# A change to a kernel

A Trainium2 kernel in Tile. Each change is traced through the code before it is run; then its result is given, and at the end why.

## The inputs

From the reference program:

~~~python
D_MODEL = 1024
BATCH = 1
SEQ = 512
DEPTH = 1
CHUNK = 64
N_HEADS_A = 4
HEAD_DIM_A = 64
WIDTH_A = N_HEADS_A * 2 * HEAD_DIM_A
Q_BLOCK = 128
N_HEADS_B = 8
HEAD_DIM_B = 64
WIDTH_B = N_HEADS_B * HEAD_DIM_B
N_PREV_CHUNKS = 8
REL_CLIP = 128
IN_COLS = 3 * WIDTH_A + 3 * WIDTH_B + 2 * D_MODEL
N_EXPERTS = 32
TOP_K = 4
D_FF = 1024
SWIGLU_ALPHA = 1.702
SWIGLU_LIMIT = 7.0
EXPERT_BLOCK = 128
DEEPNORM_ALPHA = (2 * DEPTH) ** 0.25
DEEPNORM_BETA = (8 * DEPTH) ** -0.25
LN_EPS = 1e-5
HEAD_DIM = D_MODEL // 16
NSA_HEADS = 6
NSA_KV_GROUPS = 2
NSA_HPG = NSA_HEADS // NSA_KV_GROUPS
CMP_BLOCK = 32
CMP_STRIDE = 16
CMP_HIDDEN = 2 * HEAD_DIM
SLC_BLOCK = 64
SLC_TOPN = 16
WINDOW = 512
NSA_QBLOCK = 64
FORCE_BONUS = 1000.0
NEG_BIG = -1e30
LB_FLOOR = 1e-30
SB_HEADS = 4
SB_QBLOCK = 128
HG_HEADS = 6
HG_KDIM = HEAD_DIM
HG_VDIM = HEAD_DIM
HG_CHUNK = 64
NUM_BUCKETS = 32
MAX_DISTANCE = 128
D_NSA = NSA_HEADS * HEAD_DIM
D_KV = NSA_KV_GROUPS * HEAD_DIM
D_SB = SB_HEADS * HEAD_DIM
def setup_inputs(seed=0):
    out = dict(first_inputs(seed))
    for name, value in second_inputs(seed + 1).items():
        if name != "x":
            out[name + "_2"] = value
    return out
def setup_inputs(seed=0):
    import zlib
    import numpy as np
    out = dict(_drawn_inputs(seed))
    spreads = {}
    factors = {'b_gate': 8.0,
     'lambda_q1': 24.477,
     'lambda_k1': 3.869,
     'lambda_q2': 4.906,
     'lambda_k2': 6.718,
     'subln_w': 5.452,
     'rel_bias': 8.0,
     'w_branch_b': 3.459,
     'b_router': 8.0,
     'b_exp_in': 8.0,
     'b_exp_out': 8.0,
     'cmp_pos_2': 8.0,
     'w_ck1_2': 5.547,
     'w_ck2_2': 5.529,
     'hg_norm_w_2': 5.943,
     'rel_bias_2': 5.089,
     'ln_b_2': 2.667}
    for name, (base, spread) in spreads.items():
        noise = np.random.default_rng([zlib.crc32(name.encode()), seed]).standard_normal(out[name].shape)
        drawn = base * np.exp(spread * noise) if base else spread * noise
        out[name] = jnp.asarray(drawn.astype(out[name].dtype))
    for name, factor in factors.items():
        out[name] = (out[name] * factor).astype(out[name].dtype)
    return out
~~~

## The kernel

This version passes the check below. Parts that the changes do not touch are left out, as marked.

~~~python
from contextlib import ExitStack
import numpy as np
import concourse.bacc as bacc
import concourse.bass as bass
import concourse.mybir as mybir
import concourse.tile as tile
from concourse._compat import with_exitstack
from concourse.bass_utils import run_bass_kernel_spmd
F32 = mybir.dt.float32
FR = mybir.dt.float32r
BF = mybir.dt.bfloat16
I32 = mybir.dt.int32
U32 = mybir.dt.uint32
AF = mybir.ActivationFunctionType
OP = mybir.AluOpType
AX = mybir.AxisListType
NEG = -1.0e30
ALPHA = 2.0 ** 0.25
NS, NH = 17, 10
LL = 4, 2
CE = 20
LP = 1
HF, SF = 104, 85
GX = 12
OL, OS, OL2, OS2, OE = 1, 1, 3, 1, 26
PK = (0, 2)
GMAX = 7.0 * (1.0 + float(np.tanh(7.0 * 0.851)))
def f(ap):
    return ap.bitcast(F32)
def mix_in(main, fill, nm, nf):
    i = j = 0
    for _ in main:
        i += 1
        while j * nm < i * nf:
            j += 1
            if next(fill, 1):
                break
    for _ in fill:
        pass
class K:
    def __init__(self, tc, ctx, a, out, dbg):
        self.tc, self.nc, self.a, self.out, self.dbg = tc, tc.nc, a, out, dbg
        E = ctx.enter_context
        self.const = E(tc.tile_pool(name="const", bufs=1))
        self.S = E(tc.tile_pool(name="S", bufs=NS))
        self.W = E(tc.tile_pool(name="W", bufs=2))
        self.P = E(tc.tile_pool(name="P", bufs=2, space=bass.MemoryType.PSUM))
        self.D = E(tc.tile_pool(name="D", bufs=1, space=bass.MemoryType.DRAM))
        self.n = 0
        self.ws_init()
    def uid(self, s):
        self.n += 1
        return f"{s}_{self.n}"
    def slot(self, shape, dt=FR, name="s"):
        small = int(np.prod(shape[1:])) <= 1024
        return self.S.tile(shape, dt, name=self.uid(name), tag="H" if small else "S", bufs=NH if small else NS)
    def ps(self, shape, tag, bufs):
        return self.P.tile(shape, F32, name=self.uid(tag), tag=tag, bufs=bufs)
    def mm(self, shape=(128, 512)):
        return self.ps(list(shape), "mm", 4)
    def tp(self, shape=(128, 4, 128)):
        return self.ps(list(shape), "tp", 2)
    def sc(self, shape=(128, 512)):
        return self.ps(list(shape), "sc", 2)
    def w(self, shape, dt, tag, bufs=2):
        return self.W.tile(shape, dt, name=self.uid(tag), tag=tag, bufs=bufs)
    def mm3(self, out, l, r, start, stop, **kw):
        (lh, ll), (rh, rl) = l, r
        mm = self.nc.tensor.matmul
        mm(out, lh, rh, start=start, stop=False, **kw)
        mm(out, lh, rl, start=False, stop=False, **kw)
        mm(out, ll, rh, start=False, stop=stop, **kw)
    def mm3s(self, ops, start, stop):
        for x, y in ((0, 0), (0, 1), (1, 0)):
            for out, l, r in ops:
                self.nc.tensor.matmul(out, l[x], r[y], start=start and x == y, stop=stop and x == 1)
    def split(self, src, hi, lo, scale=1.0):
        nc = self.nc
        nc.scalar.activation(hi, src, AF.Copy, scale=scale)
        if scale == 1.0:
            nc.vector.tensor_tensor(lo, src, f(hi), op=OP.subtract)
        else:
            nc.vector.scalar_tensor_tensor(lo, src, scale, f(hi), op0=OP.mult, op1=OP.subtract)
    def ws_init(self):
        self.plan, self.raws, self.ready = [], [], []
        self.ws_ld = self.ws_sp = self.ws_used = 0
        self.look_l, self.look_s = 2, 1
        self.ws_cap = 1 << 30
    def ws_add(self, shape, *pieces):
        self.plan.append((shape, pieces))
    def ws_cols(self, w, c0, n):
        w3 = w.rearrange("(k p) c -> p k c", p=128)[:, :, c0:c0 + n]
        self.ws_add([128, w3.shape[1], n], (lambda r: r, w3))
# ... lines 94 to 111 left out
    def ws_get(self):
        i = self.ws_used
        self.ws_used += 1
        self.ws_pump(i + 1 + self.look_s + self.look_l, i + 1 + self.look_s)
        r = self.ready[i]
        self.ready[i] = None
        return r
    def gb(self, g, b):
        t = self.slot([128, 2, 1024], F32, "gb")
        for i, n in enumerate((g, b)):
            ap = self.a[n]
            self.nc.sync.dma_start(t[:, i, :], bass.AP(tensor=ap.tensor, offset=ap.offset, ap=[[0, 128], [1, 1024]]))
        return t[:, 0, :], t[:, 1, :]
    def consts(self):
        nc, c = self.nc, self.const
        t = self.w([128, 512], I32, "s")
        nc.gpsimd.iota(t[:, :128], pattern=[[1, 128]], base=0, channel_multiplier=-1)
        self.ident = c.tile([128, 128], F32, name="ident")
        nc.vector.tensor_scalar(self.ident, t[:, :128], 0.0, None, op0=OP.is_equal)
        self.ones = c.tile([128, 128], F32, name="ones")
        nc.vector.memset(self.ones, 1.0)
        self.eps = c.tile([128, 1], F32, name="eps")
        nc.vector.memset(self.eps, 1e-5)
        self.mhalf = c.tile([128, 8], F32, name="mhalf")
        nc.vector.memset(self.mhalf, -0.5)
    def dists(self):
        nc = self.nc
        self.dist = self.slot([128, 512], F32, "dist")
        t2 = self.w([128, 512], I32, "s")
        nc.gpsimd.iota(t2, pattern=[[1, 512]], base=-384, channel_multiplier=-1)
        nc.scalar.activation(self.dist, t2, AF.Abs)
    def ln(self, x, g, b, out, pool=1):
# ... lines 144 to 153 left out
        for i in range(2):
# ... lines 155 to 157 left out
            (nc.gpsimd if i < pool else nc.vector).tensor_tensor(out[:, sl], out[:, sl], b[:, sl], op=OP.add)
    def transp(self, src, i, hi, lo):
        nc = self.nc
        for g in range(2):
            tp = self.tp()
            for k in range(4):
                nc.tensor.transpose(tp[:, k, :], src[:, (4 * g + k) * 128:(4 * g + k + 1) * 128], self.ident)
            self.split(tp, hi[g][:, :, i * 128:(i + 1) * 128], lo[g][:, :, i * 128:(i + 1) * 128])
    def block1(self):
# ... lines 167 to 170 left out
        xT = [xs[i // 2][:, i % 2, :] for i in range(4)]
# ... lines 172 to 177 left out
        def gate_cols(n):
            jj, t, x = n // 4, n // 2 % 2, n % 2
            self.ws_cols(w_in, 3072 + t * 1024 + jj * 256 + 128 * x, 128)
# ... lines 181 to 205 left out
        hd = self.D.tile([512, 1024], F32, name="hd")
# ... lines 207 to 214 left out
        def proj_t(ps, w, c):
            for k in range(8):
                self.mm3(ps, (w[0][:, k, c:c + 128], w[1][:, k, c:c + 128]), rt(k), k == 0, k == 7)
                yield
# ... lines 219 to 240 left out
        def scores(qk, i, biases):
            kl = (i + 1) * 128
            sc = [self.sc() for _ in range(2)]
            q = slice(i * 128, i * 128 + 128)
            ps = [slice(0, 64), slice(64, 128)]
            self.mm3s([(sc[s][:, :kl], (qk[p, 0, 0, q], qk[p, 0, 1, q]), (qk[p, 1, 0, :kl], qk[p, 1, 1, :kl]))
                       for s, p in enumerate(ps)], True, True)
            return [self.softmax_exp(sc[s], kl, biases[s][:, 512 - kl:]) for s in range(2)]
        def attn_a(u):
            qk, vt = units.pop(u), vts.pop(u)
            slope = 2.0 ** (-8.0 * (u + 1) / 4)
            bias = self.w([128, 512], F32, "bias", 3)
            nc.gpsimd.tensor_scalar(bias, self.dist, slope, None, op0=OP.mult)
            nc.gpsimd.memset(bias[0:64, 448:512], -NEG)
            o = self.mm()
            aT = self.slot([128, 4, 512], F32, "aT")
            vc = slice((u % 2) * 128, (u % 2) * 128 + 128)
            def finish(i, p0):
                self.pT(p0, i, aT)
                yield
                self.pv(o, i, lambda kt: vt[:, kt, vc], aT)
            last = None
            for i in range(4):
                kl = (i + 1) * 128
                (p0, s0), (p1, s1) = scores(qk, i, (bias, bias))
                r = self.w([128, 2], F32, "rc", 4)
                nc.vector.reciprocal(r[:, 0:1], s0)
# ... lines 268 to 280 left out
            nc.tensor.matmul(ss, self.ones, sq, start=True, stop=True)
            nc.scalar.activation(sq, ss, AF.Sqrt, scale=1.0 / 128, bias=self.eps)
            rr = self.w([128, 512], F32, "p", 4)
            nc.vector.reciprocal(rr, sq)
            nc.vector.scalar_tensor_tensor(rr, o, sub, rr, op0=OP.mult, op1=OP.mult)
            self.split(rr, outT[0][0][u], outT[0][1][u])
        def attn_b(j):
            qk, vt = units.pop(j + 4), vts.pop(j + 4)
            o = [self.mm() for _ in range(2)]
            biases = []
            for s in range(2):
                hd = 2 * j + s
                bias = self.w([128, 512], F32, "bias", 3)
                nc.gpsimd.tensor_copy(bias[:, 0:256], nrb0[:, hd:hd + 1].to_broadcast([128, 256]))
                nc.scalar.dma_start(bias[:, 256:512], bass.AP(tensor=rbd.tensor, offset=rbd.offset + 384 * hd + 127,
                                                              ap=[[8 * 384 - 1, 128], [1, 256]]))
                nc.gpsimd.memset(bias[0:64, 448:512], -NEG)
                biases.append(bias)
            aTs = [self.slot([128, 4, 512], F32, "aT") for _ in range(2)]
            vc = slice((j % 2) * 128, (j % 2) * 128 + 128)
            def finish(i, ps):
                for s, p0 in enumerate(ps):
                    self.pT(p0, i, aTs[s])
                yield
                for s in range(2):
                    self.pv(o[s], i, lambda kt: vt[:, kt, vc], aTs[s])
                    yield
# ... lines 308 to 321 left out
            for s in range(2):
                hp = slice(64 * s, 64 * s + 64)
                self.split(o[s][hp], outT[1][0][j][hp], outT[1][1][j][hp])
        gts = {}
        def gate(n):
            jj, t, x = n // 4, n // 2 % 2, n % 2
            if n % 4 == 0:
                gts[jj] = self.slot([128, 2, 2, 512], F32, "gt")
            ps = self.mm()
            yield from proj_t(ps, self.ws_get(), 0)
            j = 8 * t + 2 * jj + x
            nc.scalar.activation(gts[jj][:, t, x, :], ps, AF.Tanh, scale=0.5, bias=hbg[:, j:j + 1])
        mTh = [self.slot([128, 4, 512], FR, "mTh") for _ in range(2)]
        mTl = [self.slot([128, 4, 512], FR, "mTl") for _ in range(2)]
        def branch(hf):
            for q in range(4):
# ... lines 338 to 342 left out
                for t in range(2):
                    ps = self.mm()
                    for k in range(4):
                        cs = slice(q % 2 * 128, q % 2 * 128 + 128)
                        self.mm3(ps, (wts[t][0][:, k, cs], wts[t][1][:, k, cs]),
                                 (outT[t][0][k], outT[t][1][k]), k == 0, k == 3)
                        yield
# ... lines 350 to 352 left out
                nc.vector.tensor_tensor(m[0], m[0], m[1], op=OP.add)
                self.split(m[0], mTh[hf][:, q, :], mTl[hf][:, q, :], scale=0.5)
        def fill(u):
            if u < 7:
                yield from unit_proj(u + 1)
            for n in range(u, GX if u == 7 else u + 1):
                yield from gate(n)
        first = unit_proj(0)
        for i in range(4):
            h = self.slot([128, 1024], F32, "h4")
            self.ln(xT[i], g, b, h, LP)
            nc.sync.dma_start(hd[i * 128:(i + 1) * 128, :], h)
            self.transp(h, i, hTh, hTl)
            for _ in range(4 * (i > 0) + 4 * (i == 3)):
                next(first)
        self.look_l, self.look_s = 2, 1
        for _ in first:
# ... lines 370 to 374 left out
        sub = c.tile([128, 1], F32, name="sub")
        nc.scalar.dma_start(sub, a["subln_w"].rearrange("(p o) -> p o", o=1))
        bgate = c.tile([128, 16], F32, name="bgate")
        nc.scalar.dma_start(bgate, a["b_gate"])
        lamj = self.w([128, 512], F32, "s")[:, :64]
        lams = c.tile([128, 4], F32, name="lams")
# ... lines 381 to 384 left out
        nlam = c.tile([128, 1], F32, name="nlam")
        nc.vector.scalar_tensor_tensor(nlam, lams[:, 1:2], -0.2, lams[:, 0:1], op0=OP.add, op1=OP.subtract)
        nc.vector.tensor_scalar(sub, sub, 0.8, None, op0=OP.mult)
        hbg = c.tile([128, 16], F32, name="hbg")
        nc.vector.tensor_scalar(hbg, bgate, 0.5, None, op0=OP.mult)
        for u in range(8):
            if u == 2:
                rbd = self.D.tile([128, 8, 384], F32, name="rbd")
                nrb0 = c.tile([128, 8], F32, name="nrb0")
                for hf in range(2):
# ... lines 395 to 401 left out
                    nc.vector.tensor_copy(nrb0[:, 4 * hf:4 * hf + 4], rb[:, :, 0])
            g = attn_a(u) if u < 4 else attn_b(u - 4)
            mix_in(g, fill(u), 8 if u < 4 else 16, (8 * (GX - 7) if u == 7 else 24 if u % 2 == 0 else 40))
        if self.dbg == "attn":
            for br in range(2):
                for k in range(4):
                    t = self.w([128, 512], F32, "p", 4)
                    nc.vector.tensor_tensor(t, f(outT[br][0][k]), f(outT[br][1][k]), op=OP.add)
                    nc.sync.dma_start(self.out[(br * 4 + k) * 128:(br * 4 + k + 1) * 128, :], t)
            return
        for hf in range(2):
# ... lines 413 to 418 left out
        if self.dbg == "merged":
            for k in range(8):
                t = self.w([128, 512], F32, "p", 4)
                nc.vector.tensor_tensor(t, f(mTh[k // 4][:, k % 4, :]), f(mTl[k // 4][:, k % 4, :]), op=OP.add)
                nc.sync.dma_start(self.out[k * 128:(k + 1) * 128, :], t)
            return
        self.look_l, self.look_s = OL, OS
        self.moe_consts()
        self.moe_bias()
        h1d = self.D.tile([512, 1024], F32, name="h1d")
        self.h1d = h1d
        def sink(i, h1):
            tk = slice(128 * i, 128 * i + 128)
            nc.scalar.dma_start(h1d[tk, :], h1)
            if self.dbg == "h1":
                nc.sync.dma_start(self.out[tk, :], h1)
            self.route(i, h1)
            nc.scalar.activation(self.acc[i // 2][:, i % 2, :], h1, AF.Copy, scale=ALPHA)
# ... lines 437 to 440 left out
        def w_in(e):
            for k in range(8):
                self.ws_add([128, 2048], (lambda r: r, a["w_exp_in"][e, k * 128:(k + 1) * 128, :]))
        def w_out(e):
            for k in range(4):
                self.ws_add([128, 2, 1024], (lambda r: r, a["w_exp_out"][e, k * 256:(k + 1) * 256, :]
                                             .rearrange("(k p) c -> p k c", p=128)))
# ... lines 448 to 454 left out
    def moe_consts(self):
# ... lines 456 to 458 left out
        self.br = c.tile([128, 32], F32, name="br")
        ap = a["b_router"]
        nc.scalar.dma_start(self.br, bass.AP(tensor=ap.tensor, offset=ap.offset, ap=[[0, 128], [1, 32]]))
        it = self.w([128, 512], I32, "s")
        nc.gpsimd.iota(it[:, :128], pattern=[[1, 128]], base=1, channel_multiplier=0)
        self.iota1 = c.tile([128, 128], F32, name="iota1")
        nc.vector.tensor_copy(self.iota1, it[:, :128])
        self.iota32 = c.tile([128, 32], F32, name="iota32")
        nc.vector.tensor_scalar(self.iota32, self.iota1[:, :32], -1.0, None, op0=OP.add)
        it = self.w([128, 512], I32, "s")
        nc.gpsimd.iota(it[:, :128], pattern=[[1, 128]], base=0, channel_multiplier=-1)
        self.tri = c.tile([128, 128], BF, name="tri")
        nc.vector.tensor_scalar(self.tri, it[:, :128], 0.0, None, op0=OP.is_gt)
        self.onesb = c.tile([128, 128], BF, name="onesb")
        nc.vector.memset(self.onesb, 1.0)
        self.pidx = c.tile([128, 1], F32, name="pidx")
        nc.vector.tensor_scalar(self.pidx, it[:, 0:1], -1.0, None, op0=OP.mult)
        self.pbig = c.tile([128, 1], F32, name="pbig")
        nc.vector.tensor_scalar(self.pbig, self.pidx, 65536.0, None, op0=OP.add)
        self.pidx1 = c.tile([128, 1], F32, name="pidx1")
        nc.vector.tensor_scalar(self.pidx1, self.pidx, 1.0, None, op0=OP.add)
        e64 = c.tile([64, 32], FR, name="e64")
        for i in range(2):
            sl = slice(32 * i, 32 * i + 32)
            nc.vector.tensor_copy(e64[sl, :], self.ident[sl, sl])
        self.e64 = e64
        self.selb = c.tile([128, 4, 32], BF, name="selb")
        self.posm = c.tile([128, 4, 32], F32, name="posm")
        self.V = c.tile([128, 4, 32, 4], BF, name="V")
# ... lines 488 to 490 left out
        self.gk = c.tile([128, 4, 4], F32, name="gk")
        self.gate_in = {}
        self.G = c.tile([128, 4, 32], F32, name="G")
        self.ybuf = self.D.tile([2048, 1024], F32, name="ybuf")
        self.identb = c.tile([128, 128], BF, name="identb")
        nc.vector.tensor_copy(self.identb, self.ident)
    def oh4(self, ixf):
        oh = self.w([128, 4, 32], F32, "oh4", 1)
        self.nc.vector.tensor_tensor(oh, self.iota32[:, None, :].to_broadcast([128, 4, 32]),
                                     ixf[:, :, None].to_broadcast([128, 4, 32]), op=OP.is_equal)
        return oh
    def route(self, i, h1):
# ... lines 503 to 515 left out
        nc.vector.max(out=mx, in_=lg)
        ix = self.w([128, 8], U32, "ix")
        nc.vector.max_index(out=ix, in_max=mx, in_values=lg)
        ixf = self.w([128, 4], F32, "ixf", 4)
        nc.vector.tensor_copy(ixf, ix[:, 0:4])
        oh = self.oh4(ixf)
        sel = self.w([128, 32], F32, "sel")
# ... lines 523 to 525 left out
        for j in range(i + 1):
            nc.tensor.matmul(pp[:, :32], self.tri if j == i else self.onesb, self.selb[:, j, :], start=j == 0, stop=j == i)
        nc.vector.scalar_tensor_tensor(self.posm[:, i, :], pp[:, :32], 1.0, sel, op0=OP.add, op1=OP.mult)
        cs = self.w([128, 32], F32, "cs")
# ... lines 530 to 533 left out
    def gates_of(self, i):
# ... lines 535 to 539 left out
        sm = self.w([128, 1], F32, "gsm")
        nc.scalar.activation(g4, mx[:, 0:4], AF.Exp, bias=nm, accum_out=sm)
        nc.vector.reciprocal(sm, sm)
        nc.vector.tensor_scalar(g4, g4, sm, None, op0=OP.mult)
# ... lines 544 to 555 left out
    def moe_bias(self):
        nc, a = self.nc, self.a
        raw = self.slot([64, 2048], F32, "braw")
        for i in range(2):
            nc.scalar.dma_start(raw[32 * i:32 * i + 32, :], a["b_exp_in"])
        self.bin = self.slot([64, 2048], FR, "bin")
        nc.scalar.activation(self.bin, raw, AF.Copy)
        nc.vector.tensor_tensor(raw[32:64, :], raw[32:64, :], f(self.bin[32:64, :]), op=OP.subtract)
        nc.scalar.activation(self.bin[32:64, :], raw[32:64, :], AF.Copy)
        self.bout = self.slot([32, 1024], F32, "bout")
        nc.scalar.dma_start(self.bout, a["b_exp_out"])
# ... lines 567 to 571 left out
    def acc_bias(self):
        nc = self.nc
        for i in range(4):
# ... lines 575 to 578 left out
            for n in range(2):
                pb = self.sc()
                nsl = slice(512 * n, 512 * n + 512)
                nc.tensor.matmul(pb, gT, self.bout[:, nsl], start=True, stop=True)
                av = self.acc[i // 2][:, i % 2, nsl]
                nc.vector.tensor_tensor(av, av, pb, op=OP.add)
    def onehot(self, e):
        oh = self.w([128, 4, 128], BF, "oh", 1)
        self.nc.vector.tensor_tensor(oh, self.iota1[:, None, :].to_broadcast([128, 4, 128]),
                                     self.posm[:, :, e:e + 1].to_broadcast([128, 4, 128]), op=OP.is_equal)
        return oh
    def moe_index(self, e):
        return self.slots_of(self.onehot(e), [self.V[:, i, e, :] for i in range(4)])
    def slots_of(self, oh, V):
        nc = self.nc
        ps = self.tp()
        for i in range(4):
            nc.tensor.matmul(ps[:, 0, :4], oh[:, i, :], V[i], start=i == 0, stop=i == 3)
        ixf = self.w([128, 2], F32, "sxf")
        nc.vector.tensor_reduce(out=ixf[:, 1:2], in_=ps[:, 0, 0:4], axis=AX.X, op=OP.add)
        nc.vector.tensor_reduce(out=ixf[:, 0:1], in_=ps[:, 0, 0:3], axis=AX.X, op=OP.add)
        ix = self.w([128, 2], I32, "sx", 6)
        nc.vector.tensor_scalar(ix, ixf, self.pbig, None, op0=OP.add)
        return ix.bitcast(U32)
    def moe_gather(self, e, ix):
        nc = self.nc
        xg = self.xg[e % 2]
        nc.gpsimd.indirect_dma_start(out=xg, out_offset=None, in_=self.h1d[:, :],
                                     in_offset=bass.IndirectOffsetOnAxis(ap=ix[:, 0:1], axis=0),
                                     bounds_check=511, oob_is_err=False)
        return xg
    def t128(self, src, scale=1.0):
        nc = self.nc
        xT = [self.slot([128, 8, 128], FR, "xT") for _ in range(2)]
        for g in range(2):
            tp = self.tp()
            for k in range(4):
                nc.tensor.transpose(tp[:, k, :], src[g][:, k * 128:(k + 1) * 128], self.ident)
            ks = slice(4 * g, 4 * g + 4)
            self.split(tp, xT[0][:, ks, :], xT[1][:, ks, :], scale)
        return xT
    def moe_h(self, xT, ones, brow, get):
        nc = self.nc
        hb = [self.mm() for _ in range(4)]
        for n in range(4):
            nc.tensor.matmul(hb[n], ones, brow[:, n * 512:(n + 1) * 512], start=True, stop=False)
        for k in range(8):
            wh, wl = get()
            for n in range(4):
                nsl = slice(n * 512, n * 512 + 512)
                self.mm3(hb[n], (xT[0][:, k, :], xT[1][:, k, :]), (wh[:, nsl], wl[:, nsl]), False, k == 7)
        return hb
    def swiglu(self, hb):
        nc = self.nc
        r = []
        for n in range(2):
            t = self.w([128, 512], F32, "s", 2)
            nc.scalar.activation(t, hb[n], AF.Tanh, scale=0.851)
            u = self.w([128, 512], F32, "p", 4)
            nc.scalar.activation(u, hb[2 + n], AF.Identity, bias=1.0)
            nc.vector.scalar_tensor_tensor(t, t, 1.0, hb[n], op0=OP.add, op1=OP.mult)
            nc.vector.tensor_scalar(u, u, 8.0, -6.0, op0=OP.min, op1=OP.max)
            nc.vector.scalar_tensor_tensor(u, t, GMAX, u, op0=OP.min, op1=OP.mult)
            r.append(u)
        return r
    def moe_y(self, aT, get):
        yb = [self.sc() for _ in range(2)]
        for k2 in range(4):
            wh, wl = get()
            for kk in range(2):
                k = 2 * k2 + kk
                for n in range(2):
                    nsl = slice(n * 512, n * 512 + 512)
                    self.mm3(yb[n], (aT[0][:, k, :], aT[1][:, k, :]), (wh[:, kk, nsl], wl[:, kk, nsl]), k == 0, k == 7)
        return yb
    def y_out(self, yb, ix):
        nc = self.nc
        y = self.slot([128, 1024], F32, "h4")
        for n in range(2):
            nc.scalar.copy(y[:, n * 512:n * 512 + 512], yb[n])
        self.moe_scatter(y, ix)
    def moe_scatter(self, y, ix):
        self.nc.gpsimd.indirect_dma_start(out=self.ybuf[:, :], out_offset=bass.IndirectOffsetOnAxis(ap=ix[:, 1:2], axis=0),
                                          in_=y, in_offset=None, bounds_check=2047, oob_is_err=False)
    def plane(self, k):
        r = []
        for i in range(4):
            yp = self.slot([128, 1024], F32, "yp")
            self.nc.gpsimd.dma_start(yp, self.ybuf[k * 512 + i * 128:k * 512 + i * 128 + 128, :])
            r.append(yp)
        return k, r
    def combine(self, k, yp):
        for i in range(4):
            av = self.acc[i // 2][:, i % 2, :]
            if k in PK:
                self.nc.scalar.activation(yp[i], yp[i], AF.Copy, scale=self.gk[:, i, k:k + 1])
                self.nc.gpsimd.tensor_tensor(av, av, yp[i], op=OP.add)
            else:
                self.nc.vector.scalar_tensor_tensor(av, yp[i], self.gk[:, i, k:k + 1], av, op0=OP.mult, op1=OP.add)
    def count(self):
        nc, c = self.nc, self.const
        pc = self.sc()
        for i in range(4):
            nc.tensor.matmul(pc[:, :32], self.onesb, self.selb[:, i, :], start=i == 0, stop=i == 3)
        self.xb = xb = c.tile([128, 32], F32, name="xb")
        nc.vector.tensor_scalar(xb, pc[:, :32], 128.0, None, op0=OP.is_gt)
        for n in (256.0, 384.0):
            nc.vector.scalar_tensor_tensor(xb, pc[:, :32], n, xb, op0=OP.is_gt, op1=OP.add)
        self.nx = c.tile([128, 2], F32, name="nx")
        nc.vector.tensor_reduce(out=self.nx[:, 0:1], in_=xb, axis=AX.X, op=OP.add)
        nxi = c.tile([128, 2], I32, name="nxi")
        nc.vector.tensor_copy(nxi[:, 0:1], self.nx[:, 0:1])
        self.nxi = nxi
    def overflow(self, free):
        nc, a = self.nc, self.a
        n = nc.values_load(self.nxi[0:1, 0:1], min_val=0, max_val=16)
        with self.tc.For_i(0, n, 1) as j:
            t = self.slot([128, 256], F32, "ovf")
            jf, ef, bf, ecol = (t[:, x:x + 1] for x in range(4))
            cum, le, oe = t[:, 32:64], t[:, 64:96], t[:, 96:128]
            nc.vector.tensor_copy(jf, self.iota32[:, bass.ds(j, 1)])
            nc.vector.tensor_tensor_scan(cum, self.xb, self.iota32[:, 0:1].to_broadcast([128, 32]), 0.0, op0=OP.add, op1=OP.add)
            nc.vector.tensor_scalar(le, cum, jf, None, op0=OP.is_le)
            nc.vector.tensor_reduce(out=ef, in_=le, axis=AX.X, op=OP.add)
            nc.vector.tensor_tensor(le, le, self.xb, op=OP.mult)
            nc.vector.tensor_reduce(out=bf, in_=le, axis=AX.X, op=OP.add)
            nc.vector.tensor_tensor(bf, jf, bf, op=OP.subtract)
            nc.vector.tensor_scalar(bf, bf, 1.0, 128.0, op0=OP.add, op1=OP.mult)
            ei = self.w([128, 1], I32, "ovi", 1)
            nc.vector.tensor_copy(ei, ef)
            er = nc.sync.value_load(ei[0:1, 0:1], min_val=0, max_val=31)
            nc.vector.tensor_scalar(oe, self.iota32, ef, None, op0=OP.is_equal)
            pr = t[:, 128:256].rearrange("p (i e) -> p i e", i=4)
            pos = t[:, 4:8]
            oeb = oe[:, None, :].to_broadcast([128, 4, 32])
            nc.vector.tensor_tensor(pr, self.posm, oeb, op=OP.mult)
            nc.vector.tensor_reduce(out=pos, in_=pr, axis=AX.X, op=OP.add)
            nc.vector.tensor_scalar(pos, pos, bf, None, op0=OP.subtract)
            oh = self.w([128, 4, 128], BF, "oh", 1)
            nc.vector.tensor_tensor(oh, self.iota1[:, None, :].to_broadcast([128, 4, 128]),
                                    pos[:, :, None].to_broadcast([128, 4, 128]), op=OP.is_equal)
            V = self.w([128, 4, 4], BF, "ovV", 1)
            nc.vector.tensor_copy(V, self.V[:, :, 0, :])
            nc.vector.tensor_scalar(V[:, :, 0], pos, -1.0, self.pidx1, op0=OP.mult, op1=OP.add)
            nc.vector.tensor_tensor(pr, self.V[:, :, :, 3], oeb, op=OP.mult)
            nc.vector.tensor_reduce(out=t[:, 8:12], in_=pr, axis=AX.X, op=OP.add)
            nc.vector.tensor_copy(V[:, :, 3], t[:, 8:12])
            ix = self.slots_of(oh, [V[:, i, :] for i in range(4)])
            x = self.moe_gather(free, ix)
            xT = self.t128([x[:, :512], x[:, 512:]])
            nc.vector.tensor_scalar(ecol, self.pidx, 32.0, -32.0, op0=OP.is_ge, op1=OP.mult)
            nc.vector.tensor_tensor(ecol, ecol, self.pidx, op=OP.add)
            e64 = self.w([64, 2], FR, "ove", 1)
            nc.vector.tensor_scalar(e64[:, 0:1], ecol[:64, :], ef[:64, :], None, op0=OP.is_equal)
            raw, hi, lo = self.slot([128, 2048], F32, "oraw"), self.slot([128, 2048], FR, "ohi"), self.slot([128, 2048], FR, "olo")
            def get(w, k, shape):
                v = [x if len(shape) == 2 else x.rearrange("p (k c) -> p k c", k=2) for x in (raw, hi, lo)]
                nc.sync.dma_start(v[0], w)
                self.split(*v)
                return v[1:]
            w1 = a["w_exp_in"][bass.ds(er, 1)].rearrange("o (k p) c -> p (o k) c", p=128)
            w2 = a["w_exp_out"][bass.ds(er, 1)].rearrange("o (k p) c -> p (o k) c", p=128)
            it = iter(range(8))
            def get1():
                k = next(it)
                return get(w1[:, k, :], k, [128, 2048])
            it2 = iter(range(4))
            def get2():
                k = next(it2)
                return get(w2[:, 2 * k:2 * k + 2, :], k, [128, 2, 1024])
            hb = self.moe_h(xT, e64[:, 0:1].to_broadcast([64, 128]), self.bin, get1)
            aT = self.t128(self.swiglu(hb), 0.5)
            self.y_out(self.moe_y(aT, get2), ix)
    def moe(self):
        nc = self.nc
        self.look_l, self.look_s = LL
        self.ws_cap = self.moe_end
        self.ws_pump(self.ws_used + 5, self.ws_used + 1)
        ix, xg, xT = {}, {}, {}
        for e in range(2):
            ix[e] = self.moe_index(e)
            xg[e] = self.moe_gather(e, ix[e])
        x0 = xg.pop(0)
        xT[0] = self.t128([x0[:, :512], x0[:, 512:]])
        aT = None
        def y(e):
            self.y_out(self.moe_y(aT, self.ws_get), ix.pop(e))
        for e in range(32):
            if e == OE:
                self.overflow(e % 2)
            if e + 2 < 32:
                ix[e + 2] = self.moe_index(e + 2)
                xg[e + 2] = self.moe_gather(e + 2, ix[e + 2])
            if e == CE:
                self.block2_consts()
            if e == 1:
                for i in range(4):
                    self.gates_of(i)
                self.acc_bias()
                self.count()
            pl = {30: (0,), 31: (1,)}.get(e, ())
            if e == 31:
                oh = self.onehot(31)
                tp = self.tp()
                for i in range(4):
                    nc.tensor.matmul(tp[:, i, :], oh[:, i, :], self.identb, start=True, stop=True)
                ohT = self.slot([128, 512], FR, "ohT")
                nc.scalar.copy(ohT, tp.rearrange("p i t -> p (i t)"))
                y(30)
            pl = [self.plane(k) for k in pl]
            hb = self.moe_h(xT.pop(e), self.e64[:, e:e + 1].to_broadcast([64, 128]), self.bin, self.ws_get)
            for x in pl:
                self.combine(*x)
            r = self.swiglu(hb)
            if 0 < e < 31:
                y(e - 1)
            if e == 31:
                pl = [self.plane(k) for k in (2, 3)]
            aT = self.t128(r, 0.5)
            if e + 1 < 32:
                x1 = xg.pop(e + 1)
                xT[e + 1] = self.t128([x1[:, :512], x1[:, 512:]])
        self.ws_cap = self.moe_end + 2
        yb = self.moe_y(aT, self.ws_get)
        for x in pl:
            self.combine(*x)
        yt = self.slot([128, 2, 1024], FR, "yt")
        for n in range(2):
            nsl = slice(512 * n, 512 * n + 512)
            self.split(yb[n], yt[:, 0, nsl], yt[:, 1, nsl])
        def last(i):
            for n in range(2):
                nsl = slice(512 * n, 512 * n + 512)
                ps = self.mm()
                for x in range(2):
                    nc.tensor.matmul(ps, ohT[:, 128 * i:128 * i + 128], yt[:, x, nsl], start=x == 0, stop=x == 1)
                av = self.acc[i // 2][:, i % 2, nsl]
                nc.vector.scalar_tensor_tensor(av, ps, self.G[:, i, 31:32], av, op0=OP.mult, op1=OP.add)
        self.moe_last = last
    def softmax_exp(self, sc, kl, bias):
        nc = self.nc
        s = self.w([128, 512], F32, "s", 2)
        mn = self.w([128, 1], F32, "mn", 4)
        nc.vector.tensor_tensor_reduce(s[:, :kl], sc[:, :kl], bias, op0=OP.add, op1=OP.min, scale=1.0, scalar=3e38,
                                       accum_out=mn)
        p = self.w([128, 512], F32, "p", 4)
        sm = self.w([128, 1], F32, "sm", 6)
        nc.scalar.activation(p[:, :kl], s[:, :kl], AF.Exp, scale=-1.0, bias=mn, accum_out=sm)
        return p, sm
    def pT(self, p, i, aT):
        tp = self.tp()
        for kt in range(i + 1):
            self.nc.tensor.transpose(tp[:, kt, :], p[:, kt * 128:(kt + 1) * 128], self.ident)
        kl = 128 * i + 128
        self.nc.scalar.copy(aT[:, i, :kl], tp.rearrange("p k t -> p (k t)")[:, :kl])
    def pv(self, o, i, v, aT, start=True, stop=True):
        for kt in range(i + 1):
            self.nc.tensor.matmul(o[:, i * 128:(i + 1) * 128], v(kt), aT[:, i, kt * 128:(kt + 1) * 128],
                                  start=start and kt == 0, stop=stop and kt == i)
    def block2_plan(self):
        w, a = self.a["w_in_2"], self.a
        c0 = 0
        for n in [256] * 2 + [128] * 10 + [256, 128, 18] + [128] * 4 + ["w_ck1_2", "w_cv1_2"] + [128] * 11:
            if isinstance(n, str):
                for x in range(2):
                    self.ws_add([128, 8, 128], (lambda r: r, a[n][1024 * x:1024 * x + 1024].rearrange("(k p) c -> p k c", p=128)))
            else:
                self.ws_cols(w, c0, n)
                c0 += n
        for n in range(4):
            self.ws_cols(a["w_out_2"], n * 256, 256)
    def block2_consts(self):
# ... lines 851 to 853 left out
        self.tmask = c.tile([128, 6, 64], mybir.dt.uint8, name="tmask")
        nc.vector.tensor_copy(self.tmask.rearrange("p a b -> p (a b)"), cs[:, :384])
        self.triI = c.tile([128, 128], F32, name="triI")
        nc.vector.tensor_copy(self.triI, cs[:, 384:512])
        lb = c.tile([128, 6, 3], F32, name="lb")
        nc.scalar.dma_start(lb[:, 0, :], a["hg_lb_2"])
        self.hnw = c.tile([128, 3], F32, name="hnw")
# ... lines 861 to 871 left out
    def block2_bias(self):
# ... lines 873 to 878 left out
        self.t5d = self.D.tile([128, 6, 384], F32, name="t5d")
        self.t5f = c.tile([128, 6], F32, name="t5f")
# ... lines 881 to 899 left out
    def block2(self):
        nc, a = self.nc, self.a
        TT, TS, STT, ACT = nc.vector.tensor_tensor, nc.vector.tensor_scalar, nc.vector.scalar_tensor_tensor, nc.scalar.activation
        t2c = self.slot([128, 896], F32, "t2c")
        self.pmask, self.smask, self.sbig, self.m01 = t2c[:, :128], t2c[:, 128:256], t2c[:, 256:384], t2c[:, 384:]
        nc.sync.dma_start(t2c, a["cst"][:, 512:])
        xTh = [self.slot([128, 4, 512], FR, "xTh") for _ in range(2)]
        xTl = [self.slot([128, 4, 512], FR, "xTl") for _ in range(2)]
        x2d = self.D.tile([512, 1024], F32, name="x2d")
        g, b = self.gb("ln2_g", "ln2_b")
        rt = lambda k: (xTh[k // 4][:, k % 4, :], xTl[k // 4][:, k % 4, :])
        rtt = lambda k, i: (xTh[k // 4][:, k % 4, i * 128:(i + 1) * 128], xTl[k // 4][:, k % 4, i * 128:(i + 1) * 128])
        self.look_l, self.look_s = 1, 1
        self.ws_cap = len(self.plan)
        T = {}
        def hv_proj(i, w):
            ps = self.mm()
            for x in range(2):
                for k in range(8):
                    self.mm3(ps[:, 256 * x:256 * x + 256], rtt(k, i), (w[x][0][:, k, :], w[x][1][:, k, :]), k == 0, k == 7)
            nc.scalar.copy(T["hv"][:, i, :], ps)
        for i in range(4):
            self.moe_last(i)
        for i in range(4):
# ... lines 924 to 926 left out
            if self.dbg == "x2":
                nc.sync.dma_start(self.out[i * 128:(i + 1) * 128, :], x2)
            self.transp(x2, i, xTh, xTl)
            if i == 0:
                T["hv"] = self.slot([128, 4, 512], F32, "hv")
                whv = [self.ws_get() for _ in range(2)]
            else:
                hv_proj(i - 1, whv)
        hv_proj(3, whv)
        if self.dbg == "x2":
            return
        def proj_t(n=128):
            w = self.ws_get()
            ps = self.mm()
            for k in range(8):
                self.mm3(ps[:n], (w[0][:, k, :], w[1][:, k, :]), rt(k), k == 0, k == 7)
                yield
            self.pj = ps
        def P_fq(j):
            T["hj", j] = self.slot([128, 4, 512], F32, "hj")
            yield from proj_t()
            nc.vector.tensor_copy(T["hj", j][:, 0, :], self.pj)
            yield from proj_t()
            nc.scalar.copy(T["hj", j][:, 1, :], self.pj)
        def P_stick():
            for n, sc in (("sq", 0.125), ("sk", 1.0)):
                T[n] = self.slot([128, 2, 2, 512], FR, n)
                for j in range(2):
                    yield from proj_t()
                    self.split(self.pj, T[n][:, 0, j, :], T[n][:, 1, j, :], scale=sc)
            T["sv"] = self.slot([128, 4, 256], F32, "sv")
            w = self.ws_get()
            for i2 in range(2):
                ps = self.mm()
                for i in range(2):
                    for k in range(8):
                        self.mm3(ps[:, 256 * i:256 * i + 256], rtt(k, 2 * i2 + i), (w[0][:, k, :], w[1][:, k, :]),
                                 k == 0, k == 7)
                        if k % 2:
                            yield
                nc.scalar.copy(T["sv"][:, 2 * i2:2 * i2 + 2, :], ps.rearrange("p (i d) -> p i d", i=2))
        def P_v():
# ... lines 969 to 984 left out
            TS(T["g"], tp[:, :, :18], 0.5, 0.5, op0=OP.mult, op1=OP.add)
            T["k"] = self.slot([128, 2, 2, 512], FR, "nk")
            for t in range(2):
                yield from proj_t()
                self.split(self.pj, T["k"][:, t, 0, :], T["k"][:, t, 1, :])
        def P_compress():
            Ys = []
            pos = self.w([128, 16], F32, "pos", 1)
            nc.sync.dma_start(pos, a["cmp_pos_2"])
            for t in range(2):
                yield from proj_t()
                Yr = self.slot([128, 16, 2, 32], F32, "Yr")
                Y = self.slot([128, 16, 2, 64], FR, "Y")
# ... lines 998 to 1003 left out
                nc.gpsimd.tensor_copy(Yr[:, :, :, 31], pos[:, :, None].to_broadcast([128, 16, 2]))
                self.split(Yr, Yv[:, 0], Yv[:, 1])
                Ys.append(Y)
            cw = self.slot([128, 704], F32, "cw")
            w2 = cw[:, 0:256].rearrange("p (a b c) -> p a b c", a=2, b=2)
            kr, vr = cw[:, 256:320], cw[:64, 320:448]
            nc.gpsimd.memset(cw[:, 256:448], 0.0)
            for t, n in enumerate(("w_ck2_2", "w_cv2_2")):
                for s in range(2):
                    nc.sync.dma_start(w2[:, t, s, :], a[n])
            for t in range(2):
                ps = self.sc()
                for jj in range(16):
                    if jj % 8 == 0:
                        w = self.ws_get()
                    nc.tensor.matmul(ps[:, :128], w[0][:, jj % 8, :], Ys[t][:, jj].rearrange("p x n -> p (x n)"),
                                     start=jj == 0, stop=False)
                    nc.tensor.matmul(ps[:, :64], w[1][:, jj % 8, :], Ys[t][:, jj, 0, :], start=False, stop=jj == 15)
                    if jj % 2:
                        yield
# ... lines 1024 to 1035 left out
                ps = self.sc()
                w2t = w2[:, t].rearrange("p s d -> p (s d)")
                if t == 0:
                    nc.tensor.matmul(ps[:, :64], w2t, x, start=True, stop=True)
                    for g in range(2):
                        nc.vector.tensor_copy(kr[64 * g:64 * g + 64, 32 * g:32 * g + 32], ps[64 * g:64 * g + 64, 32 * g:32 * g + 32])
                    T["kc"] = self.slot([128, 2, 64], FR, "kc")
                    self.split(kr, T["kc"][:, 0, :], T["kc"][:, 1, :])
                else:
                    nc.tensor.matmul(ps[:64, :128], x, w2t, start=True, stop=True)
                    for g in range(2):
                        nc.vector.tensor_copy(vr[32 * g:32 * g + 32, 64 * g:64 * g + 64], ps[32 * g:32 * g + 32, 64 * g:64 * g + 64])
                    T["vc"] = vr
        def P_nq():
            nq = [self.slot([128, 2, 2, 512], FR, "nq") for j in range(2)]
            T["nq"] = [nq[j // 2][:, j % 2] for j in range(3)]
            for j in range(3):
                yield from proj_t()
                self.split(self.pj, T["nq"][j][:, 0, :], T["nq"][j][:, 1, :], scale=-0.125)
        def silu(dst):
            t = self.w([128, 512], F32, "s", 2)
            ACT(t, self.pj, AF.Tanh, scale=0.5)
            STT(dst, t, 1.0, self.pj, op0=OP.add, op1=OP.mult)
        mT = {}
        def mslot(j):
            q = j // 4
            if q not in mT:
                mT[q] = self.slot([128, 4, 512], FR, "mTh"), self.slot([128, 4, 512], FR, "mTl")
            return mT[q][0][:, j % 4, :], mT[q][1][:, j % 4, :]
        def P_zh():
            for j in range(3):
                yield from proj_t()
                z = self.slot([128, 512], F32, "z")
                silu(z)
                tp = self.tp()
                for c in range(4):
                    nc.tensor.transpose(tp[:, c, :], T["ho"][:, j, 128 * c:128 * c + 128], self.ident)
                t = self.w([128, 512], F32, "p", 4)
                STT(t, tp.rearrange("p c t -> p (c t)"), self.hnw[:, j:j + 1], z, op0=OP.mult, op1=OP.mult)
                self.split(t, *mslot(5 + j), scale=0.5)
        def P_z():
            z4, z1 = self.slot([128, 4, 512], F32, "z4"), self.slot([128, 512], F32, "z1")
            T["z"] = [z4[:, x, :] for x in range(4)] + [z1]
            for j in range(5):
                yield from proj_t()
                silu(T["z"][j])
        def mix(j, o):
            t = self.w([128, 512], F32, "p", 4)
            for s in range(2):
                hp = slice(64 * s, 64 * s + 64)
                TT(t[hp], T["z"][j][hp], o[s][hp], op=OP.mult)
            self.split(t, *mslot(j), scale=0.5)
        def hgrn():
            T["ho"] = self.slot([128, 3, 512], F32, "ho")
            lb = self.lb
            for j in range(3):
                f_, q, lf, key = (T["hj", j][:, x, :] for x in range(4))
                ACT(key, f_, AF.Abs)
                ACT(key, key, AF.Exp, scale=-1.0)
                ACT(key, key, AF.Ln, bias=1.0)
                STT(key, f_, 0.0, key, op0=OP.min, op1=OP.subtract)
                ACT(lf, key, AF.Exp)
                ACT(lf, lf, AF.Ln, scale=lb[:, 4, j:j + 1], bias=lb[:, 2, j:j + 1])
                TT(key, key, f_, op=OP.subtract)
                ACT(key, key, AF.Exp, bias=lb[:, 5, j:j + 1])
                yield
                B = f_
# ... lines 1103 to 1114 left out
                yield
                hps = slice(0, 64), slice(64, 128)
                ps = self.sc(), self.tp()
                ps = ps[0], ps[1].rearrange("p i t -> p (i t)")
                for c in range(4):
                    cs = slice(128 * c, 128 * c + 128)
                    for hh, hp in enumerate(hps):
                        nc.tensor.matmul(ps[hh][:, cs], K2[hp, cs], Q2[hp, cs], start=True, stop=True)
# ... lines 1123 to 1126 left out
                for lv in range(6):
                    half = 2 << lv
                    L = S4[:, 2 + lv % 2, :]
# ... lines 1130 to 1132 left out
                    R = Bv[:, :, 0, half - 1:half].to_broadcast([128, 4 * nb, half])
# ... lines 1134 to 1151 left out
                QK = self.slot([128, 2, 512], F32, "hw")
# ... lines 1153 to 1159 left out
                D = self.w([128, 4], F32, "hD")
# ... lines 1161 to 1168 left out
                S = self.w([128, 128], F32, "hS", 2)
# ... lines 1170 to 1172 left out
                for c in range(4):
                    cs = slice(128 * c, 128 * c + 128)
                    if c < 3:
                        U = self.sc()
# ... lines 1177 to 1199 left out
        def stick():
            c0 = (0, 0, 384, 640)
            def pair():
                return self.slot([128, 2, 512], F32, "sa"), self.slot([128, 2, 768], F32, "sb")
            def at(p, kt, x=slice(None)):
                return p[kt > 0][:, x, c0[kt]:c0[kt] + 512 - 128 * kt]
            for j in range(2):
# ... lines 1207 to 1298 left out
                def finish(i, br, ps):
                    for s, p0 in enumerate(ps):
                        self.pT(p0, i, aTs[br][s])
                    yield
                    for s in range(2):
                        self.pv(o[s], i, lambda kt: T["v"][:, br, kt, :], aTs[br][s], False, br == 1 and i == 3)
                        yield
# ... lines 1306 to 1329 left out
        def chain(*gs):
            for x in gs:
                yield from x
# ... lines 1333 to 1376 left out
def tile_kernel(ctx: ExitStack, tc: tile.TileContext, a, out, dbg=None):
    k = K(tc, ctx, a, out, dbg)
    k.block1()
    if dbg not in ("attn", "merged", "h1"):
        k.moe()
        k.block2()
# ... lines 1383 to 1394 left out
    def pair(c0):
        return [c0 + 64 * h + d for h in (0, 3, 1, 4, 2, 5) for d in range(64)]
    def span(c0, n):
        return list(range(c0, c0 + n))
# ... lines 1399 to 1427 left out
def build(arrs, out_shape=(512, 1024), dbg=None):
    nc = bacc.Bacc("TRN2", target_bir_lowering=False, num_devices=1)
    aps = {}
    for n, v in arrs.items():
        aps[n] = nc.dram_tensor(f"in_{n}_dram", v.shape, mybir.dt.from_np(v.dtype), kind="ExternalInput").ap()
    o = nc.dram_tensor("out_0_dram", out_shape, F32, kind="ExternalOutput").ap()
    with tile.TileContext(nc) as tc:
        tile_kernel(tc, aps, o, dbg)
    return nc
def kernel(**inputs):
    arrs = lay_out(inputs)
    nc = build(arrs)
    r = run_bass_kernel_spmd(nc, [{f"in_{n}_dram": v for n, v in arrs.items()}], core_ids=[0])
    return r.results[0]["out_0_dram"].reshape(1, 512, 1024)
~~~

## The check

Each version is built for the chip and then run in the instruction-level simulator with its race detector on. The run must end, and the outputs must be finite and agree with the reference within bounds. A version can fail by a data race, a semaphore race, a deadlock, NaN or inf, wrong values, a read of memory that it has not written, or a refusal by the build. The simulator fills memory that was never written with NaN and refuses most reads of bytes that still belong to an earlier tile. Tile gives a tile its slot at its first write; tiles of one tag take their slots in the order in which the code first writes them, while other ready work may be reordered; a deadlock over slots is found when the kernel is built. The race detector takes semaphore waits and drains, with what follows from them, as order. Queue order serves between TensorE's matmuls and transposes, except in the row-tile case below; on another engine it does not order a compute instruction's write after an earlier compute instruction's read, whatever the distance. It also counts as data races, when nothing orders them, two engines on one PSUM bank and 32-partition quadrant, reads included; two matmuls from different row tiles of one tiling mode into one bank and quadrant; and two Pool instructions in which different Q7 cores both read or both write the same 16 partitions, the cores being counted from each operand's start partition. A wait on an engine's compute instruction covers its earlier compute instructions. Most reads of SBUF or PSUM bytes last written under another tensor's name are refused, padding included.

## Change 1, to the kernel above

~~~diff
--- before.py
+++ after.py
@@ -622,11 +622,12 @@
         hb = [self.mm() for _ in range(4)]
         for n in range(4):
             nc.tensor.matmul(hb[n], ones, brow[:, n * 512:(n + 1) * 512], start=True, stop=False)
-        for k in range(8):
+        k = n = 0
+        while k < 8:
             wh, wl = get()
-            for n in range(4):
-                nsl = slice(n * 512, n * 512 + 512)
-                self.mm3(hb[n], (xT[0][:, k, :], xT[1][:, k, :]), (wh[:, nsl], wl[:, nsl]), False, k == 7)
+            for c in range(0, wh.shape[1], 512):
+                self.mm3(hb[n], (xT[0][:, k, :], xT[1][:, k, :]), (wh[:, c:c + 512], wl[:, c:c + 512]), False, k == 7)
+                k, n = k + n // 3, (n + 1) % 4
         return hb
     def swiglu(self, hb):
         nc = self.nc
@@ -643,13 +644,14 @@
         return r
     def moe_y(self, aT, get):
         yb = [self.sc() for _ in range(2)]
-        for k2 in range(4):
+        k = 0
+        while k < 8:
             wh, wl = get()
-            for kk in range(2):
-                k = 2 * k2 + kk
+            for kk in range(wh.shape[1]):
                 for n in range(2):
                     nsl = slice(n * 512, n * 512 + 512)
                     self.mm3(yb[n], (aT[0][:, k, :], aT[1][:, k, :]), (wh[:, kk, nsl], wl[:, kk, nsl]), k == 0, k == 7)
+                k += 1
         return yb
     def y_out(self, yb, ix):
         nc = self.nc
@@ -730,23 +732,23 @@
             nc.vector.tensor_tensor(ecol, ecol, self.pidx, op=OP.add)
             e64 = self.w([64, 2], FR, "ove", 1)
             nc.vector.tensor_scalar(e64[:, 0:1], ecol[:64, :], ef[:64, :], None, op0=OP.is_equal)
-            raw, hi, lo = self.slot([128, 2048], F32, "oraw"), self.slot([128, 2048], FR, "ohi"), self.slot([128, 2048], FR, "olo")
-            def get(w, k, shape):
-                v = [x if len(shape) == 2 else x.rearrange("p (k c) -> p k c", k=2) for x in (raw, hi, lo)]
-                nc.sync.dma_start(v[0], w)
-                self.split(*v)
-                return v[1:]
+            raw, hi, lo = self.slot([128, 1024], F32, "oraw"), self.slot([128, 1024], FR, "ohi"), self.slot([128, 1024], FR, "olo")
             w1 = a["w_exp_in"][bass.ds(er, 1)].rearrange("o (k p) c -> p (o k) c", p=128)
             w2 = a["w_exp_out"][bass.ds(er, 1)].rearrange("o (k p) c -> p (o k) c", p=128)
-            it = iter(range(8))
-            def get1():
-                k = next(it)
-                return get(w1[:, k, :], k, [128, 2048])
-            it2 = iter(range(4))
+            def pieces():
+                for k in range(8):
+                    for n in range(2):
+                        yield w1[:, k, n * 1024:n * 1024 + 1024]
+                for k in range(8):
+                    yield w2[:, k, :]
+            it = pieces()
+            def get():
+                nc.sync.dma_start(raw, next(it))
+                self.split(raw, hi, lo)
+                return hi, lo
             def get2():
-                k = next(it2)
-                return get(w2[:, 2 * k:2 * k + 2, :], k, [128, 2, 1024])
-            hb = self.moe_h(xT, e64[:, 0:1].to_broadcast([64, 128]), self.bin, get1)
+                return [x[:, None, :] for x in get()]
+            hb = self.moe_h(xT, e64[:, 0:1].to_broadcast([64, 128]), self.bin, get)
             aT = self.t128(self.swiglu(hb), 0.5)
             self.y_out(self.moe_y(aT, get2), ix)
     def moe(self):
~~~

### Trace

1. The diff in order.
 - `moe_h`: the fixed loop `for k in range(8)` with `for n in range(4)` becomes a walk over 512-column pieces of whatever `get()` returns. It touches `hb[0..3]` (PSUM tag "mm", 4 buffers), `k`, `n` and `wh.shape[1]`.
 - `moe_y`: `k2` and `kk` become a running `k` and `range(wh.shape[1])`. It touches `yb[0..1]` (tag "sc", 2 buffers).
 - `overflow` tiles: `raw`, `hi`, `lo` shrink from [128, 2048] to [128, 1024]. The `slot` rule moves them from tag "S" (17) to tag "H" (10).
 - `overflow` loads: `get1`/`get2` and two iterators become one generator `pieces()` of 24 pieces, with `get2` adding a unit axis.

2. `moe_h` with the ordinary weights. The plan gives `self.ws_add([128, 2048], ...)`, so `range(0, 2048, 512)` gives c = 0, 512, 1024, 1536.
 - Trip 1 starts at k=0, n=0. The matmul uses `hb[0]`, then k = 0 + 0//3 = 0 and n = 1. The next two give n=2 and n=3 with k=0. At n=3 the matmul uses `hb[3]` with c=1536, then k = 0 + 3//3 = 1 and n=0.
 - A middle piece, k=4, runs c=0..1536 on `hb[0..3]` and leaves k=5.
 - The last piece has k=7, so `k == 7` gives stop=True on each of the four banks; after n=3, k=8 and the while ends. `get` has been called 8 times.
 Does any `mm3` see an already advanced k? No: `k, n = k + n // 3, (n + 1) % 4` stands after it. The matmul sequence is the old one.

3. `moe_h` with the overflow pieces, 1024 columns.
 - Call 1: c=0 on `hb[0]`, c=512 on `hb[1]`, leaving n=2, k=0.
 - Call 2: c=0 on `hb[2]`, c=512 on `hb[3]`, leaving n=0, k=1.
 - Calls 9 and 10 serve k=4. Calls 15 and 16 serve k=7 and leave k=8, so 16 calls are made.
 The generator yields `w1[:, 0, 0:1024]`, then `w1[:, 0, 1024:2048]`, then k=1. Call 2 therefore brings columns 1024..2047, which are those of `hb[2]` and `hb[3]`. The pairing is right.

4. Accumulation flags. Each bank is opened by the bias matmul with `start=True, stop=False`, and the four `hb` tiles are four banks of 512 fp32. The later matmuls use start=False. The Trainium skill's page on PSUM says a first matmul clears the bits of its own bank and written quadrants only, so interleaving four banks loses nothing.

5. `moe_y`. Ordinary pieces are [128, 2, 1024]: `range(2)` runs kk=0,1 and k goes 0,1 | 2,3 | 4,5 | 6,7, four calls. Overflow pieces are `x[:, None, :]` of [128, 1024], so the shape is [128, 1, 1024], kk=0 only, and eight calls are made. start=`k == 0` holds for both n at k=0, since `k += 1` is outside the n loop; stop comes at k=7. The operand `wh[:, 0, nsl]` is [128, 512] with unit step and contraction over the same 128 partitions. A None index is already used on tiles, as in `self.iota1[:, None, :]`.

6. The generator's second half. After 16 pieces it yields `w2[:, k, :]` for k=0..7, each [128, 1024] and matching `raw`. `moe_y` takes those eight and the generator is at 24 of 24. Could `get2` draw a w1 piece? `moe_h` is traced before `moe_y`, and its 16th call is its last, so no. `pieces` reads `w1` and `w2`, both defined above it. Row k*128+p lands in partition p, matching `aT[0][:, k, :]`.

7. Who writes `raw`, `hi`, `lo` before they are read? `nc.sync.dma_start(raw, next(it))` fills all 1024 columns. `split` then writes `hi` by ScalarE and `lo` by VectorE from `src` and `f(hi)`. All reads lie within 1024 columns. Reuse of the same three tiles 24 times puts a DMA write after two engine reads, and writes of `hi` and `lo` after TensorE reads. Tile tracks these write-after-read pairs through each tile's accesses and supplies the waits. The DMA is a 128-partition HWDGE copy with rows of 4 KiB and no cast. `hi` and `lo` stay float32r, written by compute engines.

8. Slots of tag "S". Three fewer are wanted inside the loop, so pressure there falls.

9. Slots of tag "H", ten in all. `e == OE` is 26. What is held when the loop is entered?
 - `aT` of expert 25: two tiles [128, 8, 128] = 1024 elements, hence "H". They are read by `y(25)`, which follows the loop.
 - `xT[26]`: two tiles, read by `moe_h` after the loop.
 That is 4 held. `bout` [32, 1024] is "H", but its last printed reader is `acc_bias` at e == 1. `ohT`, `yp` and the tiles made in `block2` itself come later. `h4` of expert 24 is drained by its scatter and can be waited for.

10. Inside the loop, first writes in code order: `t` ("ovf") makes 5; overflow `xT` twice makes 7; `raw` 8, `hi` 9, `lo` 10. That fits even with `t` unreleased. `t` has its last reader in `e64` anyway (`ef[:64, :]`), giving 9. Then `t128(self.swiglu(hb), 0.5)` wants two: the overflow `xT` pair is done once `moe_h` ends, so the count is 4 + 3 + 2 = 9. `y` of `y_out` is a tenth. It fits on the printed holders.

11. `self.xg` is the open item. Its creation is in an unprinted line. If it were two [128, 1024] "H" slots, the peak would be 4 + 2 + 2 + 3 = 11 against 10: `lo` could not get a slot until `xT` is free, and `xT` is read by matmuls that need `lo`. If it is one [128, 2, 1024] tile, as each tile of `acc` appears to be from its indexing, it takes an "S" slot and the peak stays 10. The printed lines do not settle this, so it stays a risk and not a finding.

12. Does shrinking the tiles change the pool's bytes? Tag sizes are set by the largest tile: 8 KiB for "S" and 4 KiB for "H", both unchanged. No PSUM tag gains a tile.

13. Weighing. Index order, flags, shapes and coverage close exactly. The riskiest new access is the first write of `lo` in tag "H", closed on the printed holders by the count in step 10 (4 + 1 + 2 + 3 = 10). The remaining danger is a slot deadlock at build from a long-lived "H" tile in unprinted lines, `xg` above all. The forecast is a pass, with that deadlock as the serious alternative.

Verdict before the run: it passes the check (chance of passing: 56 in 100).

### Result

The version deadlocked.

~~~text
DeadlockException: Deadlock detected!
Tile hS_2996_15406 (needed by I-15407, InstMemset from kernel.py::1172) is waiting for a slot of tag 'hS' of pool 'W' (bufs=2); all of that tag's slots are held by hS_2906_14727, hS_2951_15042.
Tile ovf_2408_11853 (needed by I-11841, BassTileLoopBlock from kernel.py::697) is waiting for a slot of tag 'H' of pool 'S' (bufs=10); only 4 of that tag's slots are held (by xT_2400_11795, xT_2401_11796, xT_2404_11811, xT_2405_11812), but this control-flow block can't start until as many are free as its body uses.
Tile whi_2453_12244 (needed by I-12246, InstActivation from kernel.py::79) is waiting for a slot of tag 'S' of pool 'S' (bufs=17); all of that tag's slots are held by acc_743_3411, acc_744_3412, bin_740_3400, raw_2393_11753, raw_2396_11771, raw_2446_12206, raw_2449_12224, raw_2452_12242, whi_2394_11755, whi_2397_11773, whi_2447_12208, whi_2450_12226, wlo_2395_11756, wlo_2398_11774, wlo_2448_12209, wlo_2451_12227, xg_742_3406.
If the tiles on a line above must be live at the same time, raise bufs= for their tag or give some of them another tag.
  line 1441, in kernel: nc = build(arrs)
  line 1436, in build: with tile.TileContext(nc) as tc:
~~~

## Trying a fix

The `ovf_2408` line names the fault: `BassTileLoopBlock` waits on tag "H", bufs=10, with only 4 held: the `xT` pairs 2400/2401 and 2404/2405, which fit `aT` of expert 25 and `xT[26]`. Both are read after the loop, so 6 are free. The body writes `ovf`, four `xT`/`aT` tiles and `h4`: 6 tiles, an exact fit before. `raw, hi, lo` at 1024 elements fall under `slot`'s limit and make 9. Steps 9 and 10 subtract released tiles, but the block wants its whole demand at entry; that it counts all 9 is likely. The 17-slot line (one `xg`) and the `hS` line concern other tags and look like followers. A repair can take the staging out of "H" while keeping 1024-column pieces. Tag "S" held it before; raising `NH` would cost space.

~~~diff
--- before.py
+++ after.py
@@ -733,5 +733,7 @@
             e64 = self.w([64, 2], FR, "ove", 1)
             nc.vector.tensor_scalar(e64[:, 0:1], ecol[:64, :], ef[:64, :], None, op0=OP.is_equal)
-            raw, hi, lo = self.slot([128, 1024], F32, "oraw"), self.slot([128, 1024], FR, "ohi"), self.slot([128, 1024], FR, "olo")
+            raw = self.slot([128, 2, 1024], F32, "oraw")[:, 0, :]
+            hl = self.slot([128, 2, 1024], FR, "ohl")
+            hi, lo = hl[:, 0, :], hl[:, 1, :]
             w1 = a["w_exp_in"][bass.ds(er, 1)].rearrange("o (k p) c -> p (o k) c", p=128)
             w2 = a["w_exp_out"][bass.ds(er, 1)].rearrange("o (k p) c -> p (o k) c", p=128)
~~~

The body is back to 6 "H" tiles beside the 4 held, exactly 10. It asks for two "S" tiles where the passing version asked for three, and being a user of "S" again it should take its turn before the later weight pieces. Pool bytes are unchanged. `yt` already holds a split pair in one tile, and None indexing works on slices such as `oe`. The remaining risk is a hidden slot shortage or an access fault in the new pieces; a pass is likely. Chance of passing: 87 in 100.

The patched version passed the check.

The run confirms that taking the staging tiles out of tag "H" is enough; the patched version was not run on a chip. The patch cures the fault for the check. It does not show how the block counts tiles, nor whether the shared `hl` tile was needed. All 24 half-sized pieces stay. Given up are the smaller slots: `raw` now fills half of an "S" slot.

## Why change 1 failed

The message gives the deciding rule: a control-flow block cannot start until as many slots of a tag are free as its body uses. The old body used six "H" tiles, exactly the free count, and that protected it.

That the count is of tiles used, up to the tag's buffer count, and not of the live peak is inferred: the live peak is at most six and would have fitted.

On a chip. The build stops while the instructions are being ordered, so no program exists and nothing reaches a chip.

The trace in hindsight. Step 10 went wrong. It counted up to ten at `lo` (step 13 writes this as "4 + 1 + 2 + 3 = 10") and then let slots return inside the loop ("4 + 3 + 2 = 9"), as if the body took slots one at a time like straight code. The loop block must find its slots free at entry. With step 9's four holders, correctly found, the old total is ten and the new one thirteen; in the patched version it is ten again.

Step 11 placed the danger in `self.xg` and a wait by `lo`; the message shows one `xg` tile in tag "S" and names `ovf` as the "H" tile that waits. Step 13 called step 10's count closed, so its forecast of a pass fell with it. Its alternative named the right tag but the wrong cause.

To carry over. When a tile in the body of a control-flow block such as `For_i` is added, or changes size or tag, count every tile of the receiving tag that the body uses, up to the tag's buffer count, and compare it with the slots left by other tiles whose readers come after the block. While that count is within the tag's buffers, slots that the body would free along the way should not be credited.
